# Hybrid block: gated spatial mixing, gated linear recurrence, convolutional feed-forward

A Trainium2 kernel in Tile, and a series of changes to it. Each change is traced through the code, then its result is given.

The kernel runs one block over 512 tokens of width 2048: an input projection, a spatial gating branch, a gated linear recurrence branch, an output projection, a convolutional feed-forward part and a final norm. Each fp32 operand of a large matmul is split into a high and a low part, and `mm3` adds three matmuls into a PSUM bank. Most weights are streamed by `wchunk` through the `wraw`, `wh` and `wl` slots, while scalar and vector instructions do the splits, activations, scans and norms. Short-lived tiles rotate through 15 slots of tag `t`, four large row slots of tag `r` and eight PSUM banks, and longer-lived pools are stacked on a left and a right side. Semaphores are generated from the order in which the accesses to each tile are traced, and a tile's slot passes on once all its accessors are done.

## The reference

~~~python
import jax, jax.numpy as jnp
from jax import lax
import numpy as np
D_MODEL = 2048
BATCH = 1
SEQ = 512
DEPTH = 1
D_MIX = D_MODEL
GM_WIDTH = D_MIX // 2
LRU_WIDTH = D_MIX - GM_WIDTH
CHUNK = 128
GM_HEADS = 8
GM_HEAD_DIM = GM_WIDTH // GM_HEADS
LRU_HEADS = 8
LRU_BLOCK = LRU_WIDTH // LRU_HEADS
LRU_CONV = 4
LRU_C = 8.0
FFN_MULT = 3
D_FF = FFN_MULT * D_MODEL
FFN_CONV = 3
IN_COLS = 2 * GM_WIDTH + 2 * LRU_WIDTH
RMS_EPS = 1e-6
LN_EPS = 1e-5
kernel_name = "hymba_style_gmlp_rglru_convffn"
def _rmsnorm(x, g):
    xf = x.astype(jnp.float32)
    y = xf * lax.rsqrt(jnp.mean(xf * xf, axis=-1, keepdims=True) + RMS_EPS)
    return (y * g.astype(jnp.float32)).astype(x.dtype)
def _layernorm(x, g, b):
    xf = x.astype(jnp.float32)
    mu = jnp.mean(xf, axis=-1, keepdims=True)
    xc = xf - mu
    y = xc * lax.rsqrt(jnp.mean(xc * xc, axis=-1, keepdims=True) + LN_EPS)
    return (y * g.astype(jnp.float32) + b.astype(jnp.float32)).astype(x.dtype)
def _causal_dwconv(x, w, b):
    k_width = w.shape[0]
    s = x.shape[1]
    xp = jnp.pad(x, ((0, 0), (k_width - 1, 0), (0, 0)))
    y = b
    for k in range(k_width):
        y = y + xp[:, k:k + s] * w[k]
    return y
def _spatial_gating(z, v_g, v_b, ws, bs):
    u, v = jnp.split(z, 2, axis=-1)
    v = _layernorm(v, v_g, v_b)
    bsz, s, _ = v.shape
    vc = v.reshape(bsz, s // CHUNK, CHUNK, GM_HEADS, GM_HEAD_DIM)
    mask = jnp.tril(jnp.ones((CHUNK, CHUNK), dtype=bool))
    w = jnp.where(mask[None], ws, jnp.zeros((), ws.dtype))
    mixed = jnp.einsum('hts,bcshd->bcthd', w, vc) + bs.T[None, None, :, :, None]
    return u * mixed.reshape(bsz, s, GM_WIDTH)
def _lru_combine(left, right):
    a1, b1 = left
    a2, b2 = right
    return a1 * a2, a2 * b1 + b2
def _rg_lru(x, wa, ba, wx, bx, lam):
    bsz, s, w = x.shape
    xh = x.reshape(bsz, s, LRU_HEADS, LRU_BLOCK)
    r = jax.nn.sigmoid(jnp.einsum('bshi,hij->bshj', xh, wa) + ba).reshape(bsz, s, w)
    i = jax.nn.sigmoid(jnp.einsum('bshi,hij->bshj', xh, wx) + bx).reshape(bsz, s, w)
    log_a = -LRU_C * r.astype(jnp.float32) * jax.nn.softplus(-lam.astype(jnp.float32))
    a = jnp.exp(log_a)
    mult = jnp.sqrt(-jnp.expm1(2.0 * log_a))
    b = mult * (i * x).astype(jnp.float32)
    _, h = lax.associative_scan(_lru_combine, (a, b), axis=1)
    return h.astype(x.dtype)
def setup_inputs(seed: int = 0) -> dict:
    key = jax.random.key(seed)
    ks = jax.random.split(key, 24)
    f32 = jnp.float32
    L = DEPTH
    def nrm(k, shape, scale):
        return jax.random.normal(k, shape, f32) * scale
    x = jax.random.normal(ks[0], (BATCH, SEQ, D_MODEL), f32)
    norm1_g = 1.0 + nrm(ks[1], (L, D_MODEL), 0.05)
    w_in = nrm(ks[2], (L, D_MODEL, IN_COLS), D_MODEL ** -0.5)
    gm_v_g = 1.0 + nrm(ks[3], (L, GM_WIDTH), 0.05)
    gm_v_b = nrm(ks[4], (L, GM_WIDTH), 0.02)
    gm_ws = nrm(ks[5], (L, GM_HEADS, CHUNK, CHUNK), CHUNK ** -0.5)
    gm_bs = 1.0 + nrm(ks[6], (L, GM_HEADS, CHUNK), 0.1)
    lru_conv_w = nrm(ks[7], (L, LRU_CONV, LRU_WIDTH), LRU_CONV ** -0.5)
    lru_conv_b = nrm(ks[8], (L, LRU_WIDTH), 0.02)
    lru_wa = nrm(ks[9], (L, LRU_HEADS, LRU_BLOCK, LRU_BLOCK), LRU_BLOCK ** -0.5)
    lru_ba = nrm(ks[10], (L, LRU_HEADS, LRU_BLOCK), 0.02)
    lru_wx = nrm(ks[11], (L, LRU_HEADS, LRU_BLOCK, LRU_BLOCK), LRU_BLOCK ** -0.5)
    lru_bx = nrm(ks[12], (L, LRU_HEADS, LRU_BLOCK), 0.02)
    a_c = jax.random.uniform(ks[13], (L, LRU_WIDTH), f32, 0.9, 0.999)
    a_base = a_c ** (1.0 / LRU_C)
    lru_lambda = jnp.log(a_base) - jnp.log1p(-a_base)
    gm_out_g = 1.0 + nrm(ks[14], (L, GM_WIDTH), 0.05)
    lru_out_g = 1.0 + nrm(ks[15], (L, LRU_WIDTH), 0.05)
    w_out = nrm(ks[16], (L, D_MIX, D_MODEL), D_MIX ** -0.5)
    norm2_g = 1.0 + nrm(ks[17], (L, D_MODEL), 0.05)
    ffn_w_up = nrm(ks[18], (L, D_MODEL, 2 * D_FF), D_MODEL ** -0.5)
    ffn_conv_w = nrm(ks[19], (L, FFN_CONV, 2 * D_FF), FFN_CONV ** -0.5)
    ffn_conv_b = nrm(ks[20], (L, 2 * D_FF), 0.02)
    ffn_w_down = nrm(ks[21], (L, D_FF, D_MODEL), D_FF ** -0.5)
    final_g = 1.0 + nrm(ks[22], (D_MODEL,), 0.05)
    return {
        "x": x, "norm1_g": norm1_g, "w_in": w_in,
        "gm_v_g": gm_v_g, "gm_v_b": gm_v_b, "gm_ws": gm_ws, "gm_bs": gm_bs,
        "lru_conv_w": lru_conv_w, "lru_conv_b": lru_conv_b,
        "lru_wa": lru_wa, "lru_ba": lru_ba, "lru_wx": lru_wx, "lru_bx": lru_bx,
        "lru_lambda": lru_lambda, "gm_out_g": gm_out_g, "lru_out_g": lru_out_g,
        "w_out": w_out, "norm2_g": norm2_g, "ffn_w_up": ffn_w_up,
        "ffn_conv_w": ffn_conv_w, "ffn_conv_b": ffn_conv_b, "ffn_w_down": ffn_w_down,
        "final_g": final_g,
    }
def reference(x, norm1_g, w_in, gm_v_g, gm_v_b, gm_ws, gm_bs, lru_conv_w, lru_conv_b,
              lru_wa, lru_ba, lru_wx, lru_bx, lru_lambda, gm_out_g, lru_out_g, w_out,
              norm2_g, ffn_w_up, ffn_conv_w, ffn_conv_b, ffn_w_down, final_g):
    for l in range(DEPTH):
        h = _rmsnorm(x, norm1_g[l])
        p = jnp.einsum('bsd,de->bse', h, w_in[l])
        z_gm = p[..., :2 * GM_WIDTH]
        g_lru = p[..., 2 * GM_WIDTH:2 * GM_WIDTH + LRU_WIDTH]
        x_lru = p[..., 2 * GM_WIDTH + LRU_WIDTH:]
        y_gm = _spatial_gating(jax.nn.gelu(z_gm), gm_v_g[l], gm_v_b[l], gm_ws[l], gm_bs[l])
        xr = _causal_dwconv(x_lru, lru_conv_w[l], lru_conv_b[l])
        y_lru = _rg_lru(xr, lru_wa[l], lru_ba[l], lru_wx[l], lru_bx[l], lru_lambda[l])
        y_lru = y_lru * jax.nn.gelu(g_lru)
        y = jnp.concatenate([_rmsnorm(y_gm, gm_out_g[l]), _rmsnorm(y_lru, lru_out_g[l])], axis=-1)
        x = x + jnp.einsum('bse,ed->bsd', y, w_out[l])
        h = _rmsnorm(x, norm2_g[l])
        up = jnp.einsum('bsd,df->bsf', h, ffn_w_up[l])
        up = _causal_dwconv(up, ffn_conv_w[l], ffn_conv_b[l])
        gate, val = jnp.split(up, 2, axis=-1)
        x = x + jnp.einsum('bsf,fd->bsd', jax.nn.gelu(gate) * val, ffn_w_down[l])
    return _rmsnorm(x, final_g)
_drawn_inputs = setup_inputs
def setup_inputs(seed=0):
    import zlib
    import numpy as np
    out = dict(_drawn_inputs(seed))
    spreads = {}
    factors = {'gm_v_g': 3.986, 'gm_v_b': 23.824, 'lru_ba': 24.114, 'lru_bx': 8.0, 'ffn_conv_b': 4.751}
    for name, (base, spread) in spreads.items():
        noise = np.random.default_rng([zlib.crc32(name.encode()), seed]).standard_normal(out[name].shape)
        drawn = base * np.exp(spread * noise) if base else spread * noise
        out[name] = __import__('jax').numpy.asarray(drawn.astype(out[name].dtype))
    for name, factor in factors.items():
        out[name] = (out[name] * factor).astype(out[name].dtype)
    return out
~~~

## The kernel

This version passes the check below.

~~~python
from contextlib import ExitStack
import concourse.bass as bass
import concourse.tile as tile
from concourse import mybir
from concourse._compat import with_exitstack
from concourse.masks import make_identity
F32 = mybir.dt.float32
F32R = mybir.dt.float32r
I32 = mybir.dt.int32
AF = mybir.ActivationFunctionType
ALU = mybir.AluOpType
P = 128
S = 512
D = 2048
KT = D // P
NS = S // P
NH = 8
RMS_EPS = 1e-6
LN_EPS = 1e-5
LOG2E = 1.4426950408889634
LN2_HI = 0.693359375
LN2_LO = -2.12194440e-4
V_N1 = 0
V_CW = V_N1 + 16
V_CB = V_CW + 32
V_BA = V_CB + 8
V_BX = V_BA + 8
V_LAM = V_BX + 8
V_GG = V_LAM + 8
V_LG = V_GG + 8
V_N2 = V_LG + 8
V_FW = V_N2 + 16
V_FB = V_FW + 288
V_END = V_FB + 96
B_U, B_V, B_G, B_X = 0, 2, 4, 6
NG = 12
@with_exitstack
def hybrid_block(ctx: ExitStack, tc: tile.TileContext, x, xT, w_in, w_out, w_up, w_dn, wab, wsT, vec, bs, vgb, fg, out):
    nc = tc.nc
    const = ctx.enter_context(tc.tile_pool(name="const", bufs=1))
    wp = ctx.enter_context(tc.tile_pool(name="wp", bufs=2))
    tp = ctx.enter_context(tc.tile_pool(name="tp", bufs=2))
    rp = ctx.enter_context(tc.tile_pool(name="rp", bufs=4))
    pp = ctx.enter_context(tc.tile_pool(name="pp", bufs=8, space=bass.MemoryType.PSUM))
    def pool(name, side):
        return tc.alloc_tile_pool(name=name, bufs=1, side=side, reuse_waits="tile")
    def bank():
        return pp.tile([P, S], F32, name="ps", tag="ps")
    def tmp(name, n=S):
        return tp.tile([P, S + 4], F32, name=name, tag="t", bufs=15)[:, 0:n]
    vc = const.tile([P, V_END], F32, name="vc")
    nc.sync.dma_start(vc[:, 0:V_CW], vec[:, 0:V_CW])
    zeros = tmp("zeros")
    nc.vector.memset(zeros, 0.0)
    warm = bank()
    for _ in range(3):
        nc.tensor.matmul(warm, lhsT=zeros[:, 0:P], rhs=zeros, start=True, stop=True)
    table = const.tile([P, 1], F32, name="table")
    nc.scalar.activation(table, zeros[:, 0:1], AF.Gelu_apprx_tanh)
    ident = const.tile([P, P], F32, name="ident")
    make_identity(nc, ident)
    ones = const.tile([P, 1], F32, name="ones")
    nc.gpsimd.memset(ones, 1.0)
    def col(at):
        return vc[:, at:at + 1]
    def split(h, l, src):
        nc.scalar.copy(h, src)
        nc.vector.tensor_tensor(l, src, h.bitcast(F32), ALU.subtract)
    def split_scaled(h, l, src, g):
        nc.scalar.activation(h, src, AF.Identity, scale=g)
        nc.vector.scalar_tensor_tensor(l, src, g, h.bitcast(F32), ALU.mult, ALU.subtract)
    def wchunk(src, with_row=None):
        parts = []
        with tc.high_priority():
            raw = wp.tile([P, 4, 512], F32, name="wraw", tag="wraw", bufs=2)
            srcv = src.rearrange("p (a b) -> p a b", a=4)
            if with_row is None:
                nc.sync.dma_start(raw, srcv)
            for i in range(2):
                h = wp.tile([P, 2, 512], F32R, name="wh", tag="wh", bufs=3)
                l = wp.tile([P, 2, 512], F32R, name="wl", tag="wl", bufs=3)
                if with_row is None:
                    split(h, l, raw[:, 2 * i:2 * i + 2])
                else:
                    for kk in range(2):
                        nc.sync.dma_start(raw[:, 2 * i + kk], srcv[:, 2 * i + kk])
                        with_row(2 * i + kk)
                        split(h[:, kk], l[:, kk], raw[:, 2 * i + kk])
                parts.append((h, l))
        return parts
    def mm3(ps, a, b, start, stop):
        ah, al = a
        bh, bl = b
        nc.tensor.matmul(ps, lhsT=ah, rhs=bh, start=start, stop=False)
        nc.tensor.matmul(ps, lhsT=ah, rhs=bl, start=False, stop=False)
        nc.tensor.matmul(ps, lhsT=al, rhs=bh, start=False, stop=stop)
    def sl(pair, *idx):
        return tuple(t[idx] for t in pair)
    def cols(pair, i):
        return tuple(t[:, i * P:(i + 1) * P] for t in pair)
    def project(w, block, act, channel_major, between=None, with_row=None):
        ps = [bank() for _ in range(4)]
        for kc in range(4):
            parts = wchunk(w[block, kc], with_row and (lambda kk: with_row(kc * 4 + kk)))
            for i, wt in enumerate(parts):
                for kk in range(2):
                    k = kc * 4 + i * 2 + kk
                    for j in range(4):
                        if channel_major:
                            a, b = sl(wt, slice(None), kk, slice(j * P, (j + 1) * P)), act[k]
                        else:
                            a, b = cols(act[k], j), sl(wt, slice(None), kk, slice(None))
                        mm3(ps[j], a, b, k == 0, k == KT - 1)
            if between is not None:
                between(kc)
        return ps
    def add_square(acc, y, first):
        if first:
            nc.scalar.activation(acc, y, AF.Square)
        else:
            sq = tmp("sq")
            nc.scalar.activation(sq, y, AF.Square)
            nc.vector.tensor_tensor(acc, acc, sq, ALU.add)
    def rsqrt(dst, v):
        n = v.shape[-1]
        y = tp.tile([P, n], F32, name="rs_y", tag="rs_y")
        t = tp.tile([P, n], F32, name="rs_t", tag="rs_t")
        p = tp.tile([P, n], F32, name="rs_p", tag="rs_p")
        nc.vector.tensor_scalar(t.bitcast(I32), v.bitcast(I32), 1, None, ALU.logical_shift_right)
        nc.vector.tensor_scalar(y.bitcast(I32), t.bitcast(I32), -1.0, float(0x5F3759DF), ALU.mult, ALU.add)
        nc.vector.scalar_tensor_tensor(t, y, -0.5, y, ALU.mult, ALU.mult)
        nc.vector.tensor_tensor(t, t, v, ALU.mult)
        nc.vector.scalar_tensor_tensor(y, t, 1.5, y, ALU.add, ALU.mult)
        nc.vector.tensor_tensor(t, y, y, ALU.mult)
        nc.vector.tensor_tensor(t, t, v, ALU.mult)
        nc.vector.tensor_scalar(p, t, 0.375, -1.25, ALU.mult, ALU.add)
        nc.vector.tensor_tensor(t, t, p, ALU.mult)
        nc.vector.scalar_tensor_tensor(dst, t, 1.875, y, ALU.add, ALU.mult)
    def rms_rstd(dst, sums, width, n):
        m = sums.shape[-1]
        v = tp.tile([P, n], F32, name="rms_v", tag="rms_v")
        if m > 1:
            nc.vector.tensor_reduce(v, sums, mybir.AxisListType.X, ALU.add)
            sums = v
        else:
            sums = sums[:, :, 0]
        nc.vector.tensor_scalar(v, sums, 1.0 / width, RMS_EPS, ALU.mult, ALU.add)
        rsqrt(dst, v)
    def along_free(dst, r):
        ps = bank()
        for st in range(NS):
            b = tp.tile([P, P], F32, name="rb", tag="rb")
            nc.vector.tensor_copy(b, r[:, st:st + 1].to_broadcast([P, P]))
            nc.tensor.transpose(ps[:, st * P:(st + 1) * P], b, ident)
        nc.vector.tensor_copy(dst, ps)
    yl = pool("yl", "left")
    yraw = yl.tile([P, NH, S], F32, name="yraw")
    xp = pool("xp", "left")
    xg = []
    def load_xg(k):
        xt = tmp("xt")
        nc.sync.dma_start(xt, xT[:, k])
        pair = tuple(xp.tile([P, S], F32R, name=f"xg{n}", tag=f"xg{n}", bufs=KT) for n in "hl")
        split_scaled(*pair, xt, col(V_N1 + k))
        xg.append(pair)
    ss1 = const.tile([P, NS, 4], F32, name="ss1")
    rstd1 = const.tile([P, NS], F32, name="rstd1")
    rstd1b = const.tile([P, S], F32, name="rstdb", tag="rstdb")
    xv = x.rearrange("(st p) d -> st p d", p=P)
    rows = []
    def norm1(kc):
        if kc == 1:
            with tc.high_priority():
                nc.sync.dma_start(vc[:, V_CW:V_END], vec[:, V_CW:V_END])
                for st in range(NS):
                    rows.append(rp.tile([P, D], F32, name="xs1", tag="r"))
                    nc.sync.dma_start(rows[st], xv[st])
        elif kc == 2:
            for st in range(NS):
                for i in range(4):
                    nc.scalar.activation(tmp("sq"), rows[st][:, i * 512:(i + 1) * 512], AF.Square, accum_out=ss1[:, st, i:i + 1])
            rms_rstd(rstd1, ss1, D, NS)
        elif kc == 3:
            along_free(rstd1b, rstd1)
    px0 = project(w_in, B_X, xg, True, norm1, load_xg)
    hb = const.tile([P, 16], F32, name="hb")
    nc.vector.tensor_scalar(hb, vc[:, V_BA:V_BA + 16], 0.5, None, ALU.mult)
    def small(name):
        return const.tile([P, NH], F32, name=name)
    lam = vc[:, V_LAM:V_LAM + 8]
    nl, nx, nr, ne, c2 = small("nl"), small("nx"), small("nr"), small("ne"), small("c2")
    nc.vector.tensor_scalar(nl, lam, -1.0, 0.0, ALU.mult, ALU.max)
    nc.vector.tensor_scalar(nx, lam, -1.0, None, ALU.mult)
    nc.vector.tensor_tensor(nx, nx, lam, ALU.min)
    nc.vector.tensor_scalar(nx, nx, -87.0, None, ALU.max)
    nc.vector.tensor_scalar(ne, nx, LOG2E, 12582912.0, ALU.mult, ALU.add)
    nc.vector.tensor_scalar(ne, ne, 12582912.0, None, ALU.subtract)
    nc.vector.scalar_tensor_tensor(nr, ne, -LN2_HI, nx, ALU.mult, ALU.add)
    nc.vector.scalar_tensor_tensor(nr, ne, -LN2_LO, nr, ALU.mult, ALU.add)
    nc.vector.tensor_scalar(c2, nr, 1.0 / 5040, None, ALU.mult)
    for f in (720, 120, 24, 6, 2, 1):
        nc.vector.scalar_tensor_tensor(c2, c2, 1.0 / f, nr, ALU.add, ALU.mult)
    nc.vector.tensor_scalar(nx.bitcast(I32), ne, 127.0, 8388608.0, ALU.add, ALU.mult)
    nc.vector.scalar_tensor_tensor(ne, c2, 1.0, nx, ALU.add, ALU.mult)
    nc.vector.tensor_scalar(nr, ne, 2.0, None, ALU.add)
    nc.vector.reciprocal(nr, nr)
    nc.vector.tensor_tensor(nr, ne, nr, ALU.mult)
    nc.vector.tensor_tensor(nx, nr, nr, ALU.mult)
    nc.vector.tensor_scalar(c2, nx, 1.0 / 15, None, ALU.mult)
    for f in (13, 11, 9, 7, 5, 3):
        nc.vector.scalar_tensor_tensor(c2, c2, 1.0 / f, nx, ALU.add, ALU.mult)
    nc.vector.scalar_tensor_tensor(c2, c2, 1.0, nr, ALU.add, ALU.mult)
    nc.vector.scalar_tensor_tensor(c2, c2, 2.0, nl, ALU.mult, ALU.add)
    nc.vector.tensor_scalar(c2, c2, 2.0, None, ALU.mult)
    def padded(ps, scale, pad):
        t = tmp("pad", S + 4)
        nc.gpsimd.memset(t[:, 0:pad], 0.0)
        nc.vector.tensor_tensor(t[:, pad:pad + S], ps, scale, ALU.mult)
        return t
    def taps(dst, t, width, at, step, bias):
        nc.scalar.activation(dst, t[:, width - 1:width - 1 + S], AF.Identity, bias=bias, scale=col(at + (width - 1) * step))
        for i in range(width - 2, -1, -1):
            nc.vector.scalar_tensor_tensor(dst, t[:, i:i + S], col(at + i * step), dst, ALU.mult, ALU.add)
    def lru_in(ps, half):
        xr4 = rp.tile([P, 4, S], F32, name="xr4", tag="r")
        rows = [padded(ps[j], rstd1b, 3) for j in range(4)]
        for j in range(4):
            e = half * 4 + j
            taps(xr4[:, j], rows[j], 4, V_CW + e, 8, col(V_CB + e))
        return xr4
    def lru_gate(xr4, t4, half, j):
        e = half * 4 + j
        gates = []
        with tc.high_priority(offset=300):
            raw = tmp("graw", 2 * P).rearrange("p (a b) -> p a b", a=2)
            nc.sync.dma_start(raw, wab[e])
            ga = tuple(xp.tile([P, 2, P], F32R, name=f"ga{n}", tag=f"ga{n}", bufs=2) for n in "hl")
            split(*ga, raw)
        pair = tuple(yl.tile([P, S], F32R, name=f"xr{n}", tag=f"xr{n}", bufs=2) for n in "hl")
        split(*pair, xr4[:, j])
        for n in range(2):
            ps = bank()
            mm3(ps, sl(ga, slice(None), n, slice(None)), pair, True, True)
            t = tmp("gate")
            nc.scalar.activation(t, ps, AF.Tanh, bias=hb[:, n * 8 + e:n * 8 + e + 1], scale=0.5)
            gates.append(t)
        nc.scalar.activation(t4[:, j], gates[0], AF.Tanh, bias=c2[:, e:e + 1], scale=c2[:, e:e + 1])
        nc.vector.scalar_tensor_tensor(xr4[:, j], gates[1], 1.0, xr4[:, j], ALU.add, ALU.mult)
    sqs = const.tile([P, S], F32, name="sqs")
    def lru_scan(ix4, t4, half):
        s4 = rp.tile([P, 4, S], F32, name="s4", tag="r")
        nc.scalar.activation(s4, t4, AF.Sqrt)
        for j in range(4):
            t, s, b = t4[:, j], s4[:, j], ix4[:, j]
            nc.vector.tensor_scalar(s, s, 1e-18, None, ALU.max)
            q = tmp("q")
            nc.vector.reciprocal(q, s)
            nc.vector.tensor_tensor(q, q, t, ALU.mult)
            nc.vector.tensor_tensor(q, q, s, ALU.add)
            nc.vector.tensor_tensor(b, b, q, ALU.mult)
            nc.vector.tensor_scalar(q, t, 1.0, None, ALU.add)
            nc.vector.reciprocal(s, q)
            nc.vector.scalar_tensor_tensor(b, b, 0.5, s, ALU.mult, ALU.mult)
            nc.vector.scalar_tensor_tensor(t, t, 1.0, s, ALU.subtract, ALU.mult, reverse0=True)
            nc.vector.tensor_tensor_scan(s, t, b, 0.0, ALU.mult, ALU.add)
        return s4
    def lru_out(h4, gl, half):
        for j in range(4):
            e = half * 4 + j
            y = yraw[:, e]
            nc.vector.tensor_tensor(y, h4[:, j], gl[j], ALU.mult)
            add_square(sqs, y, e == 0)
    def gelu_gate(ps):
        gl = []
        for j in range(4):
            g = tmp("g")
            nc.vector.tensor_tensor(g, ps[j], rstd1b, ALU.mult)
            nc.scalar.activation(g, g, AF.Gelu_apprx_tanh)
            gl.append(g)
        return gl
    def gates_of(xr4, half):
        t4 = rp.tile([P, 4, S], F32, name="t4", tag="r")
        return t4, lambda kc: lru_gate(xr4, t4, half, kc)
    xr0 = lru_in(px0, 0)
    t0, step = gates_of(xr0, 0)
    px1 = project(w_in, B_X + 1, xg, True, step)
    xr1 = lru_in(px1, 1)
    h0 = lru_scan(xr0, t0, 0)
    gl0 = gelu_gate(project(w_in, B_G, xg, True))
    lru_out(h0, gl0, 0)
    t1, step = gates_of(xr1, 1)
    gl1 = gelu_gate(project(w_in, B_G + 1, xg, True, step))
    h1 = lru_scan(xr1, t1, 1)
    lru_out(h1, gl1, 1)
    def gelu_rows(b):
        ps = project(w_in, b, xg, False)
        t = rp.tile([P, NS, S], F32, name="uv", tag="r")
        for st in range(NS):
            nc.scalar.activation(t[:, st], ps[st], AF.Gelu_apprx_tanh, scale=rstd1[:, st:st + 1])
        return t
    vv = [gelu_rows(B_V + i) for i in range(2)]
    bn = const.tile([P, NS, 2, 6], F32, name="bn")
    mv = const.tile([P, NS, 2], F32, name="mv")
    rv = const.tile([P, NS], F32, name="rv")
    vvar = const.tile([P, NS], F32, name="vvar")
    for st in range(NS):
        for i in range(2):
            nc.vector.bn_stats(bn[:, st, i], vv[i][:, st])
        nc.vector.bn_aggr(mv[:, st], bn[:, st].rearrange("p a b -> p (a b)"))
    nc.vector.tensor_scalar(vvar, mv[:, :, 1], LN_EPS, None, ALU.add)
    rsqrt(rv, vvar)
    vgb_t = [[tmp("vgb") for _ in range(2)] for _ in range(2)]
    for a in range(2):
        for i in range(2):
            nc.sync.dma_start(vgb_t[a][i], vgb[a:a + 1, i * 512:(i + 1) * 512].broadcast_to([P, 512]))
    for i in range(2):
        for st in range(NS):
            t = vv[i][:, st]
            nc.vector.tensor_scalar(t, t, mv[:, st, 0:1], rv[:, st:st + 1], ALU.subtract, ALU.mult)
            nc.vector.tensor_tensor(t, t, vgb_t[0][i], ALU.mult)
            nc.vector.tensor_tensor(t, t, vgb_t[1][i], ALU.add)
    uu = []
    for i in range(2):
        ps = project(w_in, B_U + i, xg, True)
        t = rp.tile([P, 4, S], F32, name="uu", tag="r")
        for j in range(4):
            nc.vector.tensor_tensor(t[:, j], ps[j], rstd1b, ALU.mult)
            nc.scalar.activation(t[:, j], t[:, j], AF.Gelu_apprx_tanh)
        uu.append(t)
    xp.release()
    yg = pool("yg", "right")
    ygm = [tuple(yg.tile([P, S], F32R, name=f"ygm{n}", tag=f"ygm{n}", bufs=NH) for n in "hl") for _ in range(NH)]
    vp = pool("vp", "right")
    sqg = vp.tile([P, S], F32, name="sqg")
    ylru = []
    for e in range(NH):
        if e < 2:
            pair = tuple(yl.tile([P, S], F32R, name=f"xr{n}", tag=f"xr{n}", bufs=2) for n in "hl")
        else:
            pair = tuple(vp.tile([P, S], F32R, name=f"ylru{n}", tag=f"ylru{n}", bufs=NH - 2) for n in "hl")
        split_scaled(*pair, yraw[:, e], col(V_LG + e))
        ylru.append(pair)
    ws = vp.tile([P, NH, P], F32, name="ws")
    nc.sync.dma_start(ws, wsT.rearrange("p (h t) -> p h t", h=NH))
    nc.gpsimd.affine_select(ws, ws, pattern=[[0, NH], [1, P]], compare_op=ALU.is_ge, fill=0.0, base=0, channel_multiplier=-1)
    bsb = vp.tile([P, NH, P], F32, name="bsb")
    nc.sync.dma_start(bsb.rearrange("p h t -> p (h t)"), bs.broadcast_to([P, NH * P]))
    x2 = [None] * 4
    rstd_l = const.tile([P, NS], F32, name="rstd_l")
    rstd_g = const.tile([P, NS], F32, name="rstd_g")
    def out_proj(d, half, ysrc, rstd, x_in, between=None):
        ps = [bank() for _ in range(NS)]
        for c in range(2):
            parts = wchunk(w_out[d, half * 2 + c])
            for i, wt in enumerate(parts):
                for kk in range(2):
                    e = c * 4 + i * 2 + kk
                    for st in range(NS):
                        mm3(ps[st], cols(ysrc[e], st), sl(wt, slice(None), kk, slice(None)), e == 0, e == NH - 1)
            if between is not None:
                between(c)
        for st in range(NS):
            nc.vector.scalar_tensor_tensor(x_in[:, st], ps[st], rstd[:, st:st + 1], x_in[:, st], ALU.mult, ALU.add)
    def load_x(d):
        t = rp.tile([P, NS, 512], F32, name="x2", tag="r")
        nc.sync.dma_start(t, x.rearrange("(st p) d -> p st d", p=P)[:, :, d * 512:(d + 1) * 512])
        return t
    def channel_rstd(dst, sq):
        ps = bank()
        for st in range(NS):
            nc.tensor.matmul(ps[:, st:st + 1], lhsT=sq[:, st * P:(st + 1) * P], rhs=ones, start=True, stop=True)
        v = const.tile([P, NS, 1], F32, name="sq_s", tag="sq_s")
        nc.vector.tensor_copy(v[:, :, 0], ps[:, 0:NS])
        rms_rstd(dst, v, 1024, NS)
    def spatial(i):
        for j in range(4):
            h = i * 4 + j
            ps = bank()
            for c in range(NS):
                nc.tensor.matmul(ps[:, c * P:(c + 1) * P], lhsT=vv[i][:, c, j * P:(j + 1) * P], rhs=ws[:, h], start=True, stop=True)
            y = uu[i][:, j]
            m = tmp("mix")
            nc.vector.tensor_tensor(m.rearrange("p (c t) -> p c t", c=NS), ps.rearrange("p (c t) -> p c t", c=NS), bsb[:, h:h + 1].broadcast_to([P, NS, P]), ALU.add)
            nc.vector.tensor_tensor(y, y, m, ALU.mult)
            split_scaled(*ygm[h], y, col(V_GG + h))
            add_square(sqg, y, h == 0)
    def lru_norm(c):
        if c == 0:
            channel_rstd(rstd_l, sqs)
        spatial(c)
    x2[0] = load_x(0)
    out_proj(0, 1, ylru, rstd_l, x2[0], lru_norm)
    for d in range(1, 4):
        x2[d] = load_x(d)
        out_proj(d, 1, ylru, rstd_l, x2[d], lambda c: channel_rstd(rstd_g, sqg) if (d, c) == (3, 0) else None)
    vp.release()
    yl.release()
    np_ = pool("np_", "left")
    xn = []
    ss2 = const.tile([P, NS, 4], F32, name="ss2")
    def norm_in(d):
        for st in range(NS):
            sq = tmp("sq")
            nc.scalar.activation(sq, x2[d][:, st], AF.Square, accum_out=ss2[:, st, d:d + 1])
        for j in range(4):
            k = d * 4 + j
            ps = bank()
            for st in range(NS):
                nc.tensor.transpose(ps[:, st * P:(st + 1) * P], x2[d][:, st, j * P:(j + 1) * P], ident)
            pair = tuple(np_.tile([P, S], F32R, name=f"xn{n}", tag=f"xn{n}", bufs=KT) for n in "hl")
            split_scaled(*pair, ps, col(V_N2 + k))
            xn.append(pair)
    for d in range(4):
        out_proj(d, 0, ygm, rstd_g, x2[d], lambda c: norm_in(d - 1) if d and c == 0 else None)
    rstd2 = const.tile([P, NS], F32, name="rstd2")
    rstd2b = const.tile([P, S], F32, name="rstdb", tag="rstdb")
    def last_norm(kc):
        if kc == 0:
            norm_in(3)
            rms_rstd(rstd2, ss2, D, NS)
        elif kc == 2:
            along_free(rstd2b, rstd2)
    yg.release()
    ap = pool("ap", "right")
    def up_gate(g):
        ps = project(w_up, g, xn, True, last_norm if g == 0 else None)
        res = []
        for j in range(4):
            f = g * 4 + j
            t = padded(ps[j], rstd2b, 2)
            c = tmp("c")
            taps(c, t, 3, V_FW + f, 96, col(V_FB + f))
            nc.scalar.activation(c, c, AF.Gelu_apprx_tanh)
            res.append(c)
        return res
    def up_val(g, gates):
        ps = project(w_up, NG + g, xn, True)
        a = tuple(ap.tile([P, 4, S], F32R, name=f"a{n}", tag=f"a{n}", bufs=2) for n in "hl")
        for j in range(4):
            f = 48 + g * 4 + j
            t = padded(ps[j], rstd2b, 2)
            c = tmp("c")
            taps(c, t, 3, V_FW + f, 96, col(V_FB + f))
            nc.vector.tensor_tensor(c, c, gates[j], ALU.mult)
            split(a[0][:, j], a[1][:, j], c)
        return a
    def down(g, a):
        for d in range(4):
            ps = [bank() for _ in range(NS)]
            for i, wt in enumerate(wchunk(w_dn[g, d])):
                for kk in range(2):
                    f = i * 2 + kk
                    for st in range(NS):
                        mm3(ps[st], sl(a, slice(None), f, slice(st * P, (st + 1) * P)), sl(wt, slice(None), kk, slice(None)), f == 0, f == 3)
            for st in range(NS):
                nc.vector.tensor_tensor(x2[d][:, st], x2[d][:, st], ps[st], ALU.add)
    prev = None
    for g in range(NG):
        gates = up_gate(g)
        a = up_val(g, gates)
        if prev is not None and g < NG - 1:
            down(g - 1, prev)
        last, prev = prev, a
    np_.release()
    fp = pool("fp", "left")
    down(NG - 2, last)
    wd = []
    for d in range(4):
        raw = wp.tile([P, 2048], F32, name="wraw", tag="wraw", bufs=2)
        nc.sync.dma_start(raw, w_dn[NG - 1, d])
        pair = tuple(fp.tile([P, 4, 512], F32R, name=f"wd{n}", tag=f"wd{n}", bufs=4) for n in "hl")
        split(*pair, raw.rearrange("p (a b) -> p a b", a=4))
        wd.append(pair)
    fgb = []
    for d in range(4):
        t = tmp("fgb")
        nc.sync.dma_start(t, fg[:, d * 512:(d + 1) * 512].broadcast_to([P, 512]))
        fgb.append(t)
    ss3 = const.tile([P, NS, 5], F32, name="ss3")
    rstd3 = const.tile([P, NS], F32, name="rstd3")
    for st in range(NS):
        last_rows = st == NS - 1
        pieces = [(d, 0, 512) for d in range(4)]
        if last_rows:
            pieces[3:] = [(3, 0, 256), (3, 256, 512)]
        for n, (d, lo, hi) in enumerate(pieces):
            ps = bank()[:, 0:hi - lo]
            for f in range(4):
                mm3(ps, sl(prev, slice(None), f, slice(st * P, (st + 1) * P)), sl(wd[d], slice(None), f, slice(lo, hi)), f == 0, f == 3)
            t = x2[d][:, st, lo:hi]
            nc.vector.tensor_tensor(t, t, ps, ALU.add)
            sq = tmp("sq")
            nc.scalar.activation(sq[:, 0:hi - lo], t, AF.Square, accum_out=ss3[:, st, n:n + 1])
            if last_rows and n < 3:
                nc.gpsimd.tensor_tensor(t, t, fgb[d][:, lo:hi], ALU.mult)
        rms_rstd(rstd3[:, st:st + 1], ss3[:, st:st + 1, 0:len(pieces)], D, 1)
        r = rstd3[:, st:st + 1]
        for n, (d, lo, hi) in enumerate(pieces):
            t = x2[d][:, st, lo:hi]
            if not last_rows or n >= 3:
                nc.vector.scalar_tensor_tensor(t, t, r, fgb[d][:, lo:hi], ALU.mult, ALU.mult)
            elif n % 2:
                nc.vector.tensor_scalar(t, t, r, None, ALU.mult)
            else:
                nc.scalar.mul(t, t, r)
            eng = nc.scalar if last_rows and n % 2 == 0 else nc.sync
            eng.dma_start(out[st * P:(st + 1) * P, d * 512 + lo:d * 512 + hi], t)
    fp.release()
    ap.release()
def kernel(**inputs):
    import numpy as np
    import concourse.bacc as bacc
    from concourse.bass_utils import run_bass_kernel_spmd
    def c(a):
        return np.ascontiguousarray(a)
    i = {k: np.asarray(v) for k, v in inputs.items()}
    x = i["x"][0]
    def rows(a):
        return a.reshape(-1, P).T
    vec = np.concatenate(
        [rows(i["norm1_g"][0])]
        + [rows(i["lru_conv_w"][0, k]) for k in range(4)]
        + [rows(i["lru_conv_b"][0]), rows(i["lru_ba"][0].reshape(-1)), rows(i["lru_bx"][0].reshape(-1)), rows(i["lru_lambda"][0])]
        + [rows(i["gm_out_g"][0]), rows(i["lru_out_g"][0]), rows(i["norm2_g"][0])]
        + [rows(i["ffn_conv_w"][0, k]) for k in range(3)]
        + [rows(i["ffn_conv_b"][0])],
        axis=1,
    )
    arrays = {
        "x": c(x),
        "xT": c(x.T.reshape(KT, P, S).transpose(1, 0, 2)),
        "w_in": c(i["w_in"][0].reshape(4, 4, P, 8, 512).transpose(3, 0, 2, 1, 4)).reshape(8, 4, P, 2048),
        "w_out": c(i["w_out"][0].reshape(4, 4, P, 4, 512).transpose(3, 0, 2, 1, 4)).reshape(4, 4, P, 2048),
        "w_up": c(i["ffn_w_up"][0].reshape(4, 4, P, 24, 512).transpose(3, 0, 2, 1, 4)).reshape(24, 4, P, 2048),
        "w_dn": c(i["ffn_w_down"][0].reshape(NG, 4, P, 4, 512).transpose(0, 3, 2, 1, 4)).reshape(NG, 4, P, 2048),
        "wab": c(np.stack([i["lru_wa"][0], i["lru_wx"][0]], axis=2)),
        "wsT": c(i["gm_ws"][0].transpose(2, 0, 1)).reshape(P, 1024),
        "vec": c(vec),
        "bs": c(i["gm_bs"][0]).reshape(1, 1024),
        "vgb": c(np.stack([i["gm_v_g"][0], i["gm_v_b"][0]])),
        "fg": c(i["final_g"]).reshape(1, D),
    }
    nc = bacc.Bacc("TRN2", target_bir_lowering=False, num_devices=1)
    args = [nc.dram_tensor(n, a.shape, mybir.dt.from_np(a.dtype), kind="ExternalInput").ap() for n, a in arrays.items()]
    args.append(nc.dram_tensor("out", (S, D), F32, kind="ExternalOutput").ap())
    with tile.TileContext(nc) as tc:
        hybrid_block(tc, *args)
    r = run_bass_kernel_spmd(nc, [arrays], core_ids=[0])
    return r.results[0]["out"].reshape(1, S, D)
~~~

## The check

Each version is built for the chip and then run in the instruction-level simulator with its race detector on. The run must end, and the outputs must be finite and agree with the reference within bounds. A version can fail by a data race (a PSUM bank conflict among them), a semaphore race, a deadlock, NaN or inf, wrong values, a read of memory that it has not written, or a refusal by the build. The simulator fills memory that was never written with NaN and refuses most reads of bytes that still belong to an earlier tile. Tile gives a tile its slot at its first write; tiles of one tag take their slots in the order in which the code first writes them, while other ready work may be reordered; a deadlock over slots is found when the kernel is built.

## Change 1, to the kernel above

~~~diff
--- before.py
+++ after.py
@@ -34,6 +34,7 @@
 V_END = V_FB + 96
 B_U, B_V, B_G, B_X = 0, 2, 4, 6
 NG = 12
+AHEAD = 600
 @with_exitstack
 def hybrid_block(ctx: ExitStack, tc: tile.TileContext, x, xT, w_in, w_out, w_up, w_dn, wab, wsT, vec, bs, vgb, fg, out):
     nc = tc.nc
@@ -49,7 +50,8 @@
     def tmp(name, n=S):
         return tp.tile([P, S + 4], F32, name=name, tag="t", bufs=15)[:, 0:n]
     vc = const.tile([P, V_END], F32, name="vc")
-    nc.sync.dma_start(vc[:, 0:V_CW], vec[:, 0:V_CW])
+    with tc.high_priority(offset=2000):
+        nc.scalar.dma_start(vc[:, 0:V_CW], vec[:, 0:V_CW])
     zeros = tmp("zeros")
     nc.vector.memset(zeros, 0.0)
     warm = bank()
@@ -61,6 +63,8 @@
     make_identity(nc, ident)
     ones = const.tile([P, 1], F32, name="ones")
     nc.gpsimd.memset(ones, 1.0)
+    hb = const.tile([P, 16], F32, name="hb")
+    nc.gpsimd.tensor_scalar(hb, vc[:, V_BA:V_BA + 16], 0.5, 0.0, ALU.mult, ALU.add)
     def col(at):
         return vc[:, at:at + 1]
     def split(h, l, src):
@@ -170,7 +174,7 @@
     rows = []
     def norm1(kc):
         if kc == 1:
-            with tc.high_priority():
+            with tc.high_priority(offset=100):
                 nc.sync.dma_start(vc[:, V_CW:V_END], vec[:, V_CW:V_END])
                 for st in range(NS):
                     rows.append(rp.tile([P, D], F32, name="xs1", tag="r"))
@@ -233,7 +237,7 @@
         gates = []
         with tc.high_priority(offset=300):
             raw = tmp("graw", 2 * P).rearrange("p (a b) -> p a b", a=2)
-            nc.sync.dma_start(raw, wab[e])
+            nc.gpsimd.dma_start(raw, wab[e])
             ga = tuple(xp.tile([P, 2, P], F32R, name=f"ga{n}", tag=f"ga{n}", bufs=2) for n in "hl")
             split(*ga, raw)
         pair = tuple(yl.tile([P, S], F32R, name=f"xr{n}", tag=f"xr{n}", bufs=2) for n in "hl")
@@ -312,7 +316,7 @@
     vgb_t = [[tmp("vgb") for _ in range(2)] for _ in range(2)]
     for a in range(2):
         for i in range(2):
-            nc.sync.dma_start(vgb_t[a][i], vgb[a:a + 1, i * 512:(i + 1) * 512].broadcast_to([P, 512]))
+            nc.gpsimd.dma_start(vgb_t[a][i], vgb[a:a + 1, i * 512:(i + 1) * 512].broadcast_to([P, 512]))
     for i in range(2):
         for st in range(NS):
             t = vv[i][:, st]
@@ -341,10 +345,10 @@
         split_scaled(*pair, yraw[:, e], col(V_LG + e))
         ylru.append(pair)
     ws = vp.tile([P, NH, P], F32, name="ws")
-    nc.sync.dma_start(ws, wsT.rearrange("p (h t) -> p h t", h=NH))
+    nc.gpsimd.dma_start(ws, wsT.rearrange("p (h t) -> p h t", h=NH))
     nc.gpsimd.affine_select(ws, ws, pattern=[[0, NH], [1, P]], compare_op=ALU.is_ge, fill=0.0, base=0, channel_multiplier=-1)
     bsb = vp.tile([P, NH, P], F32, name="bsb")
-    nc.sync.dma_start(bsb.rearrange("p h t -> p (h t)"), bs.broadcast_to([P, NH * P]))
+    nc.gpsimd.dma_start(bsb.rearrange("p h t -> p (h t)"), bs.broadcast_to([P, NH * P]))
     x2 = [None] * 4
     rstd_l = const.tile([P, NS], F32, name="rstd_l")
     rstd_g = const.tile([P, NS], F32, name="rstd_g")
@@ -363,7 +367,7 @@
             nc.vector.scalar_tensor_tensor(x_in[:, st], ps[st], rstd[:, st:st + 1], x_in[:, st], ALU.mult, ALU.add)
     def load_x(d):
         t = rp.tile([P, NS, 512], F32, name="x2", tag="r")
-        nc.sync.dma_start(t, x.rearrange("(st p) d -> p st d", p=P)[:, :, d * 512:(d + 1) * 512])
+        nc.gpsimd.dma_start(t, x.rearrange("(st p) d -> p st d", p=P)[:, :, d * 512:(d + 1) * 512])
         return t
     def channel_rstd(dst, sq):
         ps = bank()
@@ -474,7 +478,7 @@
     fgb = []
     for d in range(4):
         t = tmp("fgb")
-        nc.sync.dma_start(t, fg[:, d * 512:(d + 1) * 512].broadcast_to([P, 512]))
+        nc.gpsimd.dma_start(t, fg[:, d * 512:(d + 1) * 512].broadcast_to([P, 512]))
         fgb.append(t)
     ss3 = const.tile([P, NS, 5], F32, name="ss3")
     rstd3 = const.tile([P, NS], F32, name="rstd3")
~~~

The change computes hb near the top on gpsimd as well as after the first projection, moves several loads to the scalar and gpsimd queues, and sets new priority offsets for the vc loads. Two things are to be checked: whether the columns vc[:, V_BA:V_BA + 16] are written before every instruction that reads them, and whether the two hb tiles can share their slot in const.

`V_CW` is 16, so the hoisted load of `vc[:, 0:V_CW]` writes columns 0 to 15. `V_BA` is 56, so the new `nc.gpsimd.tensor_scalar` reads columns 56 to 71. Their only writer is `nc.sync.dma_start(vc[:, V_CW:V_END], vec[:, V_CW:V_END])` in `norm1` at `kc == 1`, which `project` reaches after the early `hb` has been traced. Dependencies follow that order: the read has no earlier writer to wait for, and the load must wait for the read. `offset=100` cannot carry the load over that edge. The gpsimd instruction therefore reads 16 columns of `vc` that nothing has written.

Both `hb` tiles are `[P, 16]` under one tag of `const`, which has `bufs=1`. The early tile's only accessor is its gpsimd write, because `lru_gate` runs after `hb` is bound to the second tile. The slot passes on after that write. Since no instruction uses the early values, a chip would not be harmed; only the rule on unwritten memory is broken.

Verdict: it reads memory that it has not written, or goes out of bounds.

Result: the version read memory that it had not written, or went out of bounds.

~~~text
RuntimeError: Attempt to read data for sbuf tensor vc_70 (id: 6) accessed memory that's uninitialized
~~~

## Change 2, to the kernel above

~~~diff
--- before.py
+++ after.py
@@ -34,6 +34,7 @@
 V_END = V_FB + 96
 B_U, B_V, B_G, B_X = 0, 2, 4, 6
 NG = 12
+AHEAD = 600
 @with_exitstack
 def hybrid_block(ctx: ExitStack, tc: tile.TileContext, x, xT, w_in, w_out, w_up, w_dn, wab, wsT, vec, bs, vgb, fg, out):
     nc = tc.nc
@@ -49,7 +50,8 @@
     def tmp(name, n=S):
         return tp.tile([P, S + 4], F32, name=name, tag="t", bufs=15)[:, 0:n]
     vc = const.tile([P, V_END], F32, name="vc")
-    nc.sync.dma_start(vc[:, 0:V_CW], vec[:, 0:V_CW])
+    with tc.high_priority(offset=2000):
+        nc.scalar.dma_start(vc[:, 0:V_CW], vec[:, 0:V_CW])
     zeros = tmp("zeros")
     nc.vector.memset(zeros, 0.0)
     warm = bank()
@@ -71,7 +73,7 @@
         nc.vector.scalar_tensor_tensor(l, src, g, h.bitcast(F32), ALU.mult, ALU.subtract)
     def wchunk(src, with_row=None):
         parts = []
-        with tc.high_priority():
+        with tc.high_priority(offset=AHEAD):
             raw = wp.tile([P, 4, 512], F32, name="wraw", tag="wraw", bufs=2)
             srcv = src.rearrange("p (a b) -> p a b", a=4)
             if with_row is None:
@@ -170,7 +172,7 @@
     rows = []
     def norm1(kc):
         if kc == 1:
-            with tc.high_priority():
+            with tc.high_priority(offset=100):
                 nc.sync.dma_start(vc[:, V_CW:V_END], vec[:, V_CW:V_END])
                 for st in range(NS):
                     rows.append(rp.tile([P, D], F32, name="xs1", tag="r"))
@@ -233,7 +235,7 @@
         gates = []
         with tc.high_priority(offset=300):
             raw = tmp("graw", 2 * P).rearrange("p (a b) -> p a b", a=2)
-            nc.sync.dma_start(raw, wab[e])
+            nc.gpsimd.dma_start(raw, wab[e])
             ga = tuple(xp.tile([P, 2, P], F32R, name=f"ga{n}", tag=f"ga{n}", bufs=2) for n in "hl")
             split(*ga, raw)
         pair = tuple(yl.tile([P, S], F32R, name=f"xr{n}", tag=f"xr{n}", bufs=2) for n in "hl")
@@ -312,7 +314,7 @@
     vgb_t = [[tmp("vgb") for _ in range(2)] for _ in range(2)]
     for a in range(2):
         for i in range(2):
-            nc.sync.dma_start(vgb_t[a][i], vgb[a:a + 1, i * 512:(i + 1) * 512].broadcast_to([P, 512]))
+            nc.gpsimd.dma_start(vgb_t[a][i], vgb[a:a + 1, i * 512:(i + 1) * 512].broadcast_to([P, 512]))
     for i in range(2):
         for st in range(NS):
             t = vv[i][:, st]
@@ -341,10 +343,10 @@
         split_scaled(*pair, yraw[:, e], col(V_LG + e))
         ylru.append(pair)
     ws = vp.tile([P, NH, P], F32, name="ws")
-    nc.sync.dma_start(ws, wsT.rearrange("p (h t) -> p h t", h=NH))
+    nc.gpsimd.dma_start(ws, wsT.rearrange("p (h t) -> p h t", h=NH))
     nc.gpsimd.affine_select(ws, ws, pattern=[[0, NH], [1, P]], compare_op=ALU.is_ge, fill=0.0, base=0, channel_multiplier=-1)
     bsb = vp.tile([P, NH, P], F32, name="bsb")
-    nc.sync.dma_start(bsb.rearrange("p h t -> p (h t)"), bs.broadcast_to([P, NH * P]))
+    nc.gpsimd.dma_start(bsb.rearrange("p h t -> p (h t)"), bs.broadcast_to([P, NH * P]))
     x2 = [None] * 4
     rstd_l = const.tile([P, NS], F32, name="rstd_l")
     rstd_g = const.tile([P, NS], F32, name="rstd_g")
@@ -363,7 +365,7 @@
             nc.vector.scalar_tensor_tensor(x_in[:, st], ps[st], rstd[:, st:st + 1], x_in[:, st], ALU.mult, ALU.add)
     def load_x(d):
         t = rp.tile([P, NS, 512], F32, name="x2", tag="r")
-        nc.sync.dma_start(t, x.rearrange("(st p) d -> p st d", p=P)[:, :, d * 512:(d + 1) * 512])
+        nc.gpsimd.dma_start(t, x.rearrange("(st p) d -> p st d", p=P)[:, :, d * 512:(d + 1) * 512])
         return t
     def channel_rstd(dst, sq):
         ps = bank()
@@ -474,7 +476,7 @@
     fgb = []
     for d in range(4):
         t = tmp("fgb")
-        nc.sync.dma_start(t, fg[:, d * 512:(d + 1) * 512].broadcast_to([P, 512]))
+        nc.gpsimd.dma_start(t, fg[:, d * 512:(d + 1) * 512].broadcast_to([P, 512]))
         fgb.append(t)
     ss3 = const.tile([P, NS, 5], F32, name="ss3")
     rstd3 = const.tile([P, NS], F32, name="rstd3")
~~~

The change gives wchunk a priority offset of AHEAD, sets new offsets for the vc loads, and moves several loads from the sync queue to the scalar and gpsimd queues. Two things are to be checked: whether the wraw, wh and wl slots can always be freed without waiting on work queued behind the hoisted chunks, and whether vc[:, V_CW:V_END] is loaded before its first reader.

Each `wchunk` writes one `wraw` tile of 2 slots, two `wh` tiles of 3 and two `wl` tiles of 3. A `wraw` tile is read only by its own chunk's `split` calls. A `wh` or `wl` tile is last read by the matmuls of its half chunk, so half chunk m takes the slot of half chunk m - 3. Those matmuls, their `act` tiles and their `ps` banks all come from earlier lines. `AHEAD` ranks only ready work, and a write whose slot is held is not ready. A hoisted copy therefore enters the scalar queue after the matmuls that free its slot have been placed, and no wait points at work behind it.

Columns 16 to 495 of `vc` are loaded in `norm1` at `kc == 1`. Within that projection `load_xg` reads only `col(V_N1 + k)`, columns 0 to 15, which the scalar DMA writes. The first reader of the rest is `hb`, traced after `px0 = project(...)`, followed by `lam`. Each waits for the load's completion, whatever its queue or offset. The loads moved to gpsimd are tracked by tile in the same way, so `affine_select` still waits for the `ws` load to complete.

Verdict: it passes the check.

Result: the version passed the check.

## Change 3, on top of change 2

~~~diff
--- before.py
+++ after.py
@@ -52,6 +52,7 @@
     vc = const.tile([P, V_END], F32, name="vc")
     with tc.high_priority(offset=2000):
         nc.scalar.dma_start(vc[:, 0:V_CW], vec[:, 0:V_CW])
+    nc.scalar.dma_start(vc[:, V_CW:V_END], vec[:, V_CW:V_END])
     zeros = tmp("zeros")
     nc.vector.memset(zeros, 0.0)
     warm = bank()
@@ -148,6 +149,11 @@
             sums = sums[:, :, 0]
         nc.vector.tensor_scalar(v, sums, 1.0 / width, RMS_EPS, ALU.mult, ALU.add)
         rsqrt(dst, v)
+    def channel_rstd(dst, sq, width):
+        ps = bank()
+        for st in range(NS):
+            nc.tensor.matmul(ps[:, st:st + 1], lhsT=sq[:, st * P:(st + 1) * P], rhs=ones, start=True, stop=True)
+        rms_rstd(dst, ps[:, 0:NS].rearrange("p (a b) -> p a b", b=1), width, NS)
     def along_free(dst, r):
         ps = bank()
         for st in range(NS):
@@ -159,29 +165,19 @@
     yraw = yl.tile([P, NH, S], F32, name="yraw")
     xp = pool("xp", "left")
     xg = []
+    sqx = const.tile([P, S], F32, name="sqs")
     def load_xg(k):
         xt = tmp("xt")
         nc.sync.dma_start(xt, xT[:, k])
         pair = tuple(xp.tile([P, S], F32R, name=f"xg{n}", tag=f"xg{n}", bufs=KT) for n in "hl")
         split_scaled(*pair, xt, col(V_N1 + k))
         xg.append(pair)
-    ss1 = const.tile([P, NS, 4], F32, name="ss1")
+        add_square(sqx, xt, k == 0)
     rstd1 = const.tile([P, NS], F32, name="rstd1")
     rstd1b = const.tile([P, S], F32, name="rstdb", tag="rstdb")
-    xv = x.rearrange("(st p) d -> st p d", p=P)
-    rows = []
     def norm1(kc):
-        if kc == 1:
-            with tc.high_priority(offset=100):
-                nc.sync.dma_start(vc[:, V_CW:V_END], vec[:, V_CW:V_END])
-                for st in range(NS):
-                    rows.append(rp.tile([P, D], F32, name="xs1", tag="r"))
-                    nc.sync.dma_start(rows[st], xv[st])
-        elif kc == 2:
-            for st in range(NS):
-                for i in range(4):
-                    nc.scalar.activation(tmp("sq"), rows[st][:, i * 512:(i + 1) * 512], AF.Square, accum_out=ss1[:, st, i:i + 1])
-            rms_rstd(rstd1, ss1, D, NS)
+        if kc == 2:
+            channel_rstd(rstd1, sqx, D)
         elif kc == 3:
             along_free(rstd1b, rstd1)
     px0 = project(w_in, B_X, xg, True, norm1, load_xg)
@@ -233,7 +229,7 @@
     def lru_gate(xr4, t4, half, j):
         e = half * 4 + j
         gates = []
-        with tc.high_priority(offset=300):
+        with tc.high_priority(offset=AHEAD):
             raw = tmp("graw", 2 * P).rearrange("p (a b) -> p a b", a=2)
             nc.gpsimd.dma_start(raw, wab[e])
             ga = tuple(xp.tile([P, 2, P], F32R, name=f"ga{n}", tag=f"ga{n}", bufs=2) for n in "hl")
@@ -248,7 +244,7 @@
             gates.append(t)
         nc.scalar.activation(t4[:, j], gates[0], AF.Tanh, bias=c2[:, e:e + 1], scale=c2[:, e:e + 1])
         nc.vector.scalar_tensor_tensor(xr4[:, j], gates[1], 1.0, xr4[:, j], ALU.add, ALU.mult)
-    sqs = const.tile([P, S], F32, name="sqs")
+    sqs = sqx
     def lru_scan(ix4, t4, half):
         s4 = rp.tile([P, 4, S], F32, name="s4", tag="r")
         nc.scalar.activation(s4, t4, AF.Sqrt)
@@ -367,13 +363,6 @@
         t = rp.tile([P, NS, 512], F32, name="x2", tag="r")
         nc.gpsimd.dma_start(t, x.rearrange("(st p) d -> p st d", p=P)[:, :, d * 512:(d + 1) * 512])
         return t
-    def channel_rstd(dst, sq):
-        ps = bank()
-        for st in range(NS):
-            nc.tensor.matmul(ps[:, st:st + 1], lhsT=sq[:, st * P:(st + 1) * P], rhs=ones, start=True, stop=True)
-        v = const.tile([P, NS, 1], F32, name="sq_s", tag="sq_s")
-        nc.vector.tensor_copy(v[:, :, 0], ps[:, 0:NS])
-        rms_rstd(dst, v, 1024, NS)
     def spatial(i):
         for j in range(4):
             h = i * 4 + j
@@ -388,13 +377,13 @@
             add_square(sqg, y, h == 0)
     def lru_norm(c):
         if c == 0:
-            channel_rstd(rstd_l, sqs)
+            channel_rstd(rstd_l, sqs, 1024)
         spatial(c)
     x2[0] = load_x(0)
     out_proj(0, 1, ylru, rstd_l, x2[0], lru_norm)
     for d in range(1, 4):
         x2[d] = load_x(d)
-        out_proj(d, 1, ylru, rstd_l, x2[d], lambda c: channel_rstd(rstd_g, sqg) if (d, c) == (3, 0) else None)
+        out_proj(d, 1, ylru, rstd_l, x2[d], lambda c: channel_rstd(rstd_g, sqg, 1024) if (d, c) == (3, 0) else None)
     vp.release()
     yl.release()
     np_ = pool("np_", "left")
~~~

The change takes the first norm's sum of squares from the xT rows accumulated in sqx, reduces it through channel_rstd straight from PSUM, and reuses sqx as sqs. Two things are to be checked: whether sqx holds the squares of all KT rows when norm1 calls channel_rstd, and whether sqx has been fully read before lru_out starts writing it as sqs.

`wchunk` calls `with_row` for four rows per `kc`, and each `load_xg(k)` adds one row's squares to `sqx`. `project` calls `between(kc)` once that chunk's matmuls are traced. When `norm1` is called with `kc == 2`, rows 0 to 11 have been added; rows 12 to 15 belong to the `wchunk` of `kc == 3`, traced afterwards. The four matmuls of `channel_rstd(rstd1, sqx, D)` read `sqx` at this point, and the add for row 12 must wait for them. The sum covers 12 * 128 = 1536 channels but is multiplied by 1/2048. A quarter of the channels is missing, so for rows of even magnitude `rstd1` is too large by sqrt(4/3), about 15 percent.

The reuse as `sqs` is in order. The matmuls and the last four adds are traced before `lru_out`, whose first `add_square` overwrites the tile at `e == 0` and waits for them.

The inflated `rstd1` scales what enters `Gelu_apprx_tanh` and the gates' `Tanh`, which no later norm undoes, so the output values are wrong.

Verdict: it gives wrong values.

Result: the version gave wrong values.

~~~text
output 0 (1, 512, 2048): relative error 4.174e-02 (under 2e-2 is asked for); farthest at (0, 370, 35): 0.17707648873329163 for -0.038125813007354736
~~~

## Change 4, on top of change 2

~~~diff
--- before.py
+++ after.py
@@ -52,6 +52,7 @@
     vc = const.tile([P, V_END], F32, name="vc")
     with tc.high_priority(offset=2000):
         nc.scalar.dma_start(vc[:, 0:V_CW], vec[:, 0:V_CW])
+    nc.scalar.dma_start(vc[:, V_CW:V_END], vec[:, V_CW:V_END])
     zeros = tmp("zeros")
     nc.vector.memset(zeros, 0.0)
     warm = bank()
@@ -148,6 +149,11 @@
             sums = sums[:, :, 0]
         nc.vector.tensor_scalar(v, sums, 1.0 / width, RMS_EPS, ALU.mult, ALU.add)
         rsqrt(dst, v)
+    def channel_rstd(dst, sq, width):
+        ps = bank()
+        for st in range(NS):
+            nc.tensor.matmul(ps[:, st:st + 1], lhsT=sq[:, st * P:(st + 1) * P], rhs=ones, start=True, stop=True)
+        rms_rstd(dst, ps[:, 0:NS].rearrange("p (a b) -> p a b", b=1), width, NS)
     def along_free(dst, r):
         ps = bank()
         for st in range(NS):
@@ -159,32 +165,26 @@
     yraw = yl.tile([P, NH, S], F32, name="yraw")
     xp = pool("xp", "left")
     xg = []
+    sqx = const.tile([P, S], F32, name="sqs")
     def load_xg(k):
         xt = tmp("xt")
-        nc.sync.dma_start(xt, xT[:, k])
+        (nc.sync if k < 4 else nc.gpsimd).dma_start(xt, xT[:, k])
         pair = tuple(xp.tile([P, S], F32R, name=f"xg{n}", tag=f"xg{n}", bufs=KT) for n in "hl")
         split_scaled(*pair, xt, col(V_N1 + k))
         xg.append(pair)
-    ss1 = const.tile([P, NS, 4], F32, name="ss1")
+        add_square(sqx, xt, k == 0)
     rstd1 = const.tile([P, NS], F32, name="rstd1")
     rstd1b = const.tile([P, S], F32, name="rstdb", tag="rstdb")
-    xv = x.rearrange("(st p) d -> st p d", p=P)
-    rows = []
     def norm1(kc):
-        if kc == 1:
-            with tc.high_priority(offset=100):
-                nc.sync.dma_start(vc[:, V_CW:V_END], vec[:, V_CW:V_END])
-                for st in range(NS):
-                    rows.append(rp.tile([P, D], F32, name="xs1", tag="r"))
-                    nc.sync.dma_start(rows[st], xv[st])
-        elif kc == 2:
-            for st in range(NS):
-                for i in range(4):
-                    nc.scalar.activation(tmp("sq"), rows[st][:, i * 512:(i + 1) * 512], AF.Square, accum_out=ss1[:, st, i:i + 1])
-            rms_rstd(rstd1, ss1, D, NS)
+        if kc == 2:
+            channel_rstd(rstd1, sqx, D)
         elif kc == 3:
             along_free(rstd1b, rstd1)
-    px0 = project(w_in, B_X, xg, True, norm1, load_xg)
+    def load_rows(k):
+        upto = k + 1 if k < 4 else min(KT, 4 + (k - 3) * 3 // 2)
+        while len(xg) < upto:
+            load_xg(len(xg))
+    px0 = project(w_in, B_X, xg, True, norm1, load_rows)
     hb = const.tile([P, 16], F32, name="hb")
     nc.vector.tensor_scalar(hb, vc[:, V_BA:V_BA + 16], 0.5, None, ALU.mult)
     def small(name):
@@ -233,7 +233,7 @@
     def lru_gate(xr4, t4, half, j):
         e = half * 4 + j
         gates = []
-        with tc.high_priority(offset=300):
+        with tc.high_priority(offset=AHEAD):
             raw = tmp("graw", 2 * P).rearrange("p (a b) -> p a b", a=2)
             nc.gpsimd.dma_start(raw, wab[e])
             ga = tuple(xp.tile([P, 2, P], F32R, name=f"ga{n}", tag=f"ga{n}", bufs=2) for n in "hl")
@@ -248,7 +248,7 @@
             gates.append(t)
         nc.scalar.activation(t4[:, j], gates[0], AF.Tanh, bias=c2[:, e:e + 1], scale=c2[:, e:e + 1])
         nc.vector.scalar_tensor_tensor(xr4[:, j], gates[1], 1.0, xr4[:, j], ALU.add, ALU.mult)
-    sqs = const.tile([P, S], F32, name="sqs")
+    sqs = sqx
     def lru_scan(ix4, t4, half):
         s4 = rp.tile([P, 4, S], F32, name="s4", tag="r")
         nc.scalar.activation(s4, t4, AF.Sqrt)
@@ -367,13 +367,6 @@
         t = rp.tile([P, NS, 512], F32, name="x2", tag="r")
         nc.gpsimd.dma_start(t, x.rearrange("(st p) d -> p st d", p=P)[:, :, d * 512:(d + 1) * 512])
         return t
-    def channel_rstd(dst, sq):
-        ps = bank()
-        for st in range(NS):
-            nc.tensor.matmul(ps[:, st:st + 1], lhsT=sq[:, st * P:(st + 1) * P], rhs=ones, start=True, stop=True)
-        v = const.tile([P, NS, 1], F32, name="sq_s", tag="sq_s")
-        nc.vector.tensor_copy(v[:, :, 0], ps[:, 0:NS])
-        rms_rstd(dst, v, 1024, NS)
     def spatial(i):
         for j in range(4):
             h = i * 4 + j
@@ -388,13 +381,13 @@
             add_square(sqg, y, h == 0)
     def lru_norm(c):
         if c == 0:
-            channel_rstd(rstd_l, sqs)
+            channel_rstd(rstd_l, sqs, 1024)
         spatial(c)
     x2[0] = load_x(0)
     out_proj(0, 1, ylru, rstd_l, x2[0], lru_norm)
     for d in range(1, 4):
         x2[d] = load_x(d)
-        out_proj(d, 1, ylru, rstd_l, x2[d], lambda c: channel_rstd(rstd_g, sqg) if (d, c) == (3, 0) else None)
+        out_proj(d, 1, ylru, rstd_l, x2[d], lambda c: channel_rstd(rstd_g, sqg, 1024) if (d, c) == (3, 0) else None)
     vp.release()
     yl.release()
     np_ = pool("np_", "left")
~~~

The change accumulates the first norm's squares in sqx, reduces them through channel_rstd from PSUM, reuses sqx as sqs, and lets load_rows fetch xT rows ahead of use. Two things are to be checked: whether sqx has been fully read before lru_out starts writing it as sqs, and whether load_rows has added all KT rows to sqx when norm1 calls channel_rstd.

Four matmuls in `channel_rstd(rstd1, sqx, D)` read `sqx`, traced inside the first projection. `sqs = sqx` binds a second name to the same tile. `lru_out` is first called after the `B_G` projection, and its `add_square` at `e == 0` is a `Square` activation that overwrites the whole tile. That write waits for the four matmuls, and it carries nothing over from the norm's sum.

`project` calls `load_rows(k)` with k from 0 to 15, and `norm1` runs with `kc == 2` after k = 11. `upto` is 1, 2, 3, 4, then 5, 7, 8, 10, 11, 13, 14, 16. It is never below k + 1, so `act[k]` exists for each matmul. At k = 11 all 16 rows, 2048 channels, have been added, which agrees with the width `D`.

The four sums go to separate columns of one bank, each by a single matmul with `start=True`. The Trainium skill, page "PSUM — Partial Sum Buffer", states that this clears status bits and not data, so the earlier columns survive.

Verdict: it passes the check.

Result: the version passed the check.

## Change 5, to the kernel above

~~~diff
--- before.py
+++ after.py
@@ -491,13 +491,13 @@
             nc.vector.tensor_tensor(t, t, ps, ALU.add)
             sq = tmp("sq")
             nc.scalar.activation(sq[:, 0:hi - lo], t, AF.Square, accum_out=ss3[:, st, n:n + 1])
-            if last_rows and n < 3:
-                nc.gpsimd.tensor_tensor(t, t, fgb[d][:, lo:hi], ALU.mult)
+            if last_rows and n < 4:
+                nc.vector.tensor_tensor(t, t, fgb[d][:, lo:hi], ALU.mult)
         rms_rstd(rstd3[:, st:st + 1], ss3[:, st:st + 1, 0:len(pieces)], D, 1)
         r = rstd3[:, st:st + 1]
         for n, (d, lo, hi) in enumerate(pieces):
             t = x2[d][:, st, lo:hi]
-            if not last_rows or n >= 3:
+            if not last_rows or n == 4:
                 nc.vector.scalar_tensor_tensor(t, t, r, fgb[d][:, lo:hi], ALU.mult, ALU.mult)
             elif n % 2:
                 nc.vector.tensor_scalar(t, t, r, None, ALU.mult)
~~~

The change moves the last row tile's early multiplication by fgb from gpsimd to the vector engine and extends it from three pieces to four. Two things are to be checked: whether each piece of the last row tile is multiplied by fgb and by r exactly once, and whether the Square activation reads t before the in-place multiplication by fgb overwrites it.

For `st == 3` the list `pieces` has five entries, n = 0 to 4; the last two are columns 0 to 255 and 256 to 511 of `x2[3]`. The early multiplication covers n = 0 to 3, each with its own `fgb[d][:, lo:hi]`. In the closing loop n = 4 takes `scalar_tensor_tensor` with both `r` and `fgb`, n = 1 and 3 take `tensor_scalar` with `r`, and n = 0 and 2 take `nc.scalar.mul` with `r`. For the other three row tiles `last_rows` is false, so there is no early multiplication and all four pieces take `scalar_tensor_tensor`. Every piece gets `fgb` once and `r` once.

Within a piece the code traces the vector add into `t`, then the scalar `Square` that reads `t`, then the vector multiplication that writes `t`. Scalar and vector run separate streams, so the tile's access history supplies the order: the overwrite waits for the `Square` to complete. The `Square` itself writes only `sq` and `ss3[:, st, n:n + 1]`, so the five sums that `rms_rstd` reads are of values before `fgb`.

Verdict: it passes the check.

Result: the version passed the check.

## Change 6, on top of change 2

~~~diff
--- before.py
+++ after.py
@@ -127,26 +127,20 @@
         n = v.shape[-1]
         y = tp.tile([P, n], F32, name="rs_y", tag="rs_y")
         t = tp.tile([P, n], F32, name="rs_t", tag="rs_t")
-        p = tp.tile([P, n], F32, name="rs_p", tag="rs_p")
         nc.vector.tensor_scalar(t.bitcast(I32), v.bitcast(I32), 1, None, ALU.logical_shift_right)
         nc.vector.tensor_scalar(y.bitcast(I32), t.bitcast(I32), -1.0, float(0x5F3759DF), ALU.mult, ALU.add)
-        nc.vector.scalar_tensor_tensor(t, y, -0.5, y, ALU.mult, ALU.mult)
-        nc.vector.tensor_tensor(t, t, v, ALU.mult)
-        nc.vector.scalar_tensor_tensor(y, t, 1.5, y, ALU.add, ALU.mult)
-        nc.vector.tensor_tensor(t, y, y, ALU.mult)
-        nc.vector.tensor_tensor(t, t, v, ALU.mult)
-        nc.vector.tensor_scalar(p, t, 0.375, -1.25, ALU.mult, ALU.add)
-        nc.vector.tensor_tensor(t, t, p, ALU.mult)
-        nc.vector.scalar_tensor_tensor(dst, t, 1.875, y, ALU.add, ALU.mult)
+        for it in range(3):
+            nc.vector.scalar_tensor_tensor(t, y, -0.5, y, ALU.mult, ALU.mult)
+            nc.vector.tensor_tensor(t, t, v, ALU.mult)
+            nc.vector.scalar_tensor_tensor(dst if it == 2 else y, t, 1.5, y, ALU.add, ALU.mult)
     def rms_rstd(dst, sums, width, n):
         m = sums.shape[-1]
         v = tp.tile([P, n], F32, name="rms_v", tag="rms_v")
         if m > 1:
             nc.vector.tensor_reduce(v, sums, mybir.AxisListType.X, ALU.add)
-            sums = v
+            nc.vector.tensor_scalar(v, v, 1.0 / width, RMS_EPS, ALU.mult, ALU.add)
         else:
-            sums = sums[:, :, 0]
-        nc.vector.tensor_scalar(v, sums, 1.0 / width, RMS_EPS, ALU.mult, ALU.add)
+            nc.vector.tensor_scalar(v, sums[:, :, 0], 1.0 / width, RMS_EPS, ALU.mult, ALU.add)
         rsqrt(dst, v)
     def along_free(dst, r):
         ps = bank()
@@ -161,7 +155,7 @@
     xg = []
     def load_xg(k):
         xt = tmp("xt")
-        nc.sync.dma_start(xt, xT[:, k])
+        nc.scalar.dma_start(xt, xT[:, k])
         pair = tuple(xp.tile([P, S], F32R, name=f"xg{n}", tag=f"xg{n}", bufs=KT) for n in "hl")
         split_scaled(*pair, xt, col(V_N1 + k))
         xg.append(pair)
~~~

The change rewrites rsqrt as three Newton iterations without p, folds the scaling into both branches of rms_rstd, and issues the xT loads from the scalar queue. Two things are to be checked: whether every xt load can obtain its slot without waiting on work behind it in the scalar queue, and whether rsqrt reaches the needed accuracy with v and y intact through the last iteration.

Tag `t` has 15 slots, first written in this order: `zeros`, `xt` 0 to 11, the 16 `sq` tiles of `norm1`, then `xt` 12 to 15. The first 13 fit without a wait; `xt` 12 is the 30th tile and needs 15 earlier ones released. The Trainium skill, page "DMA: Bandwidth & Descriptors", places a DMA's semaphore wait on the issuing sequencer, so this wait holds the scalar queue. The earlier tiles are released by scalar activations, vector subtractions and the warm matmuls. The load is not ready until a slot is free, so these accessors have already been placed, and its wait points at nothing behind it.

The shift and `0x5F3759DF` give a start within 4 percent, fp32 rounding of the integers included. Each pass computes `y` times (1.5 - 0.5 * v * y * y) and turns an error e into about 1.5 * e * e: below 3e-3, 2e-5, then fp32 rounding. `v` is only read, `t` is a separate tile, and the last pass reads `y` while writing `dst`. Both branches of `rms_rstd` fill `v` first.

Verdict: it passes the check.

Result: the version passed the check.
